# A change to a kernel

A Trainium2 kernel in Tile for eight cores. Each change is traced through the code before it is run; then its result is given, and at the end why.

## The inputs

From the reference program:

~~~python
D_MODEL = 1024
BATCH = 1
SEQ = 1024
DEPTH = 1
D_MIX = D_MODEL
D_SSM = D_MIX // 2
SSM_GROUP = 16
N_SSM_GROUPS = D_SSM // SSM_GROUP
SSM_STATE = 64
N_DIR = 2
D_FOURIER = D_MIX - D_SSM
N_FOURIER_HEADS = 4
FOURIER_HEAD_DIM = D_FOURIER // N_FOURIER_HEADS
D_FF = 2816
CONV_WIDTH = 3
RMS_EPS = 1e-6
DT_MIN = 1e-3
DT_MAX = 1e-1
kernel_name = "hymba_style_s5_fnet_convffn_encoder"
_drawn_inputs = setup_float32
def setup_float32(seed: int = 0) -> dict:
    key = jax.random.key(0)
    ks = jax.random.split(key, 24)
    f32 = jnp.float32
    G, P, H = N_SSM_GROUPS, SSM_STATE, SSM_GROUP
    def nrm(k, shape, scale):
        return jax.random.normal(k, shape, f32) * scale
    x = jax.random.normal(ks[0], (BATCH, SEQ, D_MODEL), f32)
    g_mix = 1.0 + nrm(ks[1], (DEPTH, D_MODEL), 0.02)
    w_in = nrm(ks[2], (DEPTH, D_MODEL, D_MIX), D_MODEL ** -0.5)
    ssm_lam_re = -0.5 * jnp.exp(nrm(ks[3], (DEPTH, N_DIR, G, P), 0.05))
    n_idx = jnp.arange(P, dtype=f32)
    ssm_lam_im = math.pi * n_idx + nrm(ks[4], (DEPTH, N_DIR, G, P), 0.01)
    ssm_log_dt = jax.random.uniform(ks[5], (DEPTH, N_DIR, G), f32,
                                    math.log(DT_MIN), math.log(DT_MAX))
    b_scale = (2.0 * H) ** -0.5
    ssm_b_re = nrm(ks[6], (DEPTH, N_DIR, G, P, H), b_scale)
    ssm_b_im = nrm(ks[7], (DEPTH, N_DIR, G, P, H), b_scale)
    c_scale = P ** -0.5
    ssm_c_re = nrm(ks[8], (DEPTH, N_DIR, G, H, P), c_scale)
    ssm_c_im = nrm(ks[9], (DEPTH, N_DIR, G, H, P), c_scale)
    ssm_d = nrm(ks[10], (DEPTH, D_SSM), 1.0)
    w_glu = nrm(ks[11], (DEPTH, D_SSM, D_SSM), D_SSM ** -0.5)
    b_glu = nrm(ks[12], (DEPTH, D_SSM), 0.02)
    w_fourier = nrm(ks[13], (DEPTH, N_FOURIER_HEADS, FOURIER_HEAD_DIM, FOURIER_HEAD_DIM),
                    FOURIER_HEAD_DIM ** -0.5)
    w_out = nrm(ks[14], (DEPTH, D_MIX, D_MODEL), D_MIX ** -0.5)
    g_ffn = 1.0 + nrm(ks[15], (DEPTH, D_MODEL), 0.02)
    w_up = nrm(ks[16], (DEPTH, D_MODEL, 2 * D_FF), D_MODEL ** -0.5)
    conv_w = nrm(ks[17], (DEPTH, CONV_WIDTH, 2 * D_FF), CONV_WIDTH ** -0.5)
    conv_b = nrm(ks[18], (DEPTH, 2 * D_FF), 0.02)
    w_down = nrm(ks[19], (DEPTH, D_FF, D_MODEL), D_FF ** -0.5)
    g_final = 1.0 + nrm(ks[20], (D_MODEL,), 0.02)
    return {
        "x": x, "g_mix": g_mix, "w_in": w_in,
        "ssm_lam_re": ssm_lam_re, "ssm_lam_im": ssm_lam_im, "ssm_log_dt": ssm_log_dt,
        "ssm_b_re": ssm_b_re, "ssm_b_im": ssm_b_im, "ssm_c_re": ssm_c_re, "ssm_c_im": ssm_c_im,
        "ssm_d": ssm_d, "w_glu": w_glu, "b_glu": b_glu, "w_fourier": w_fourier,
        "w_out": w_out, "g_ffn": g_ffn, "w_up": w_up, "conv_w": conv_w, "conv_b": conv_b,
        "w_down": w_down, "g_final": g_final,
    }
def setup_float32(seed=0):
    import zlib
    import numpy as np
    out = dict(_drawn_inputs(seed))
    spreads = {}
    factors = {'g_mix': 4.707,
     'ssm_lam_re': 8.0,
     'b_glu': 8.0,
     'g_ffn': 4.033,
     'conv_b': 4.046,
     'g_final': 2.95}
    for name, (base, spread) in spreads.items():
        noise = np.random.default_rng([zlib.crc32(name.encode()), seed]).standard_normal(out[name].shape)
        drawn = base * np.exp(spread * noise) if base else spread * noise
        out[name] = __import__('jax').numpy.asarray(drawn.astype(out[name].dtype))
    for name, factor in factors.items():
        out[name] = (out[name] * factor).astype(out[name].dtype)
    return out
def setup_inputs():
    return {k: jnp.asarray(v).astype(jnp.bfloat16) for k, v in setup_float32(0).items()}
~~~

## The kernel

This version passes the check below. Parts that the changes do not touch are left out, as marked.

~~~python
import contextlib
import math
import ml_dtypes
import numpy as np
import concourse.bass as bass
from concourse import mybir
from concourse.libnrt import get_dma_mask_from_physical
from concourse.replica_groups import PhysicalAddress, logical_to_physical_core_id
AF = mybir.ActivationFunctionType
ALU = mybir.AluOpType
BF = mybir.dt.bfloat16
F32 = mybir.dt.float32
ALL = ("core_a", "core_b", "hbm")
GROUPS = [list(range(8))]
TWO_PI = 2.0 * math.pi
NFF = 11
UPG = ((0, 2), (2, 5), (5, 7), (7, 9), (9, 11))
NOWN = 4
NEARLY = 2
EPS = 1e-6
MAGIC = 12582912.0
TURN = 2.0 * math.pi * (1 - 1e-6)
C_ID, C_CC, C_SC, C_IOTA = 0, 128, 256, 384
C_END = 512
NK = 257
def input_shard_spec():
    return {
        "ssm_lam_re": (None, None, ALL, None),
        "ssm_lam_im": (None, None, ALL, None),
        "ssm_log_dt": (None, None, ALL),
        "ssm_b_re": (None, None, ALL, None, None),
        "ssm_b_im": (None, None, ALL, None, None),
        "ssm_c_re": (None, None, ALL, None, None),
        "ssm_c_im": (None, None, ALL, None, None),
        "ssm_d": (None, ALL),
    }
# ... lines 37 to 53 left out
def _route(arm, rank):
    base = arm.logical - arm.logical % 8
    dst = logical_to_physical_core_id(base + rank)
    return PhysicalAddress.from_phys(dst), get_dma_mask_from_physical(arm.pa.phys, dst)
def kernel(tc, ins, outs):
    nc = tc.nc
    V, S, G, T = nc.vector, nc.scalar, nc.gpsimd, nc.tensor
    out = outs[0]
    c_np, cs_np, ed_np = _constants()
    cst_d = nc.inline_tensor(c_np, "cst")
# ... lines 64 to 67 left out
    with tc.sbuf_pool(name="wp", bufs=1) as wp, tc.psum_pool(name="ps", bufs=8) as pp:
        def ps(shape, dt=F32):
            return pp.tile(shape, dt, tag="b", name="b")
        sp = wp
        def sb(shape, dt, name, pool=None):
            return (pool or sp).tile(shape, dt, name=name, tag=name)
# ... lines 74 to 76 left out
        cst = sb([128, C_END], BF, "cst_sb", wp)
        gfin = sb([128, 1024], BF, "gfin", wp)
# ... lines 79 to 92 left out
        hg = sb([128, 8, 130], BF, "hg", wp)
        hn = sb([128, 8, 130], BF, "hn", wp)
        hp = sb([128, 8, 130], BF, "hp", wp)
        sq = sb([128, 8, 130], BF, "sq", wp)
        mhalf = sb([128, 8], F32, "mhalf", wp)
        dum = sb([128, 2], F32, "dum", wp)
        epst = sb([128, 1], F32, "epst", wp)
        ident = cst[:, C_ID : C_ID + 128]
        with tc.sbuf_pool(name="fp", bufs=1) as fp:
            sp = fp
            ET = mybir.EngineType
# ... lines 104 to 113 left out
            def load_in(e, k, c):
                e.dma_start(out=wv[k // 4][:] if c else win[:, k : k + 4, :], in_=w_in[:, k : k + 4, c : c + 512])
# ... lines 116 to 121 left out
            S.activation(dum[:, 0:1], dum[:, 1:2], AF.Exp)
            nc.sync.dma_start(out=cst[:], in_=cst_d[:, :])
            nc.sync.dma_start(
                out=pst[0:4, :].rearrange("g (d p) -> g d p", d=2),
                in_=ins["ssm_lam_re"][0].rearrange("d g p -> g d p"),
            )
            wf = sb([128, 4, 128], BF, "wf")
            gmx = sb([128, 8], BF, "gmx")
            pg = sb([8, 128], BF, "pg")
# ... lines 131 to 134 left out
            for ri, nm in enumerate(("ssm_b_re", "ssm_b_im")):
                for d in range(2):
# ... lines 137 to 139 left out
                    )
            nc.sync.dma_start(out=wf[:], in_=ins["w_fourier"][0].rearrange("g p c -> p g c"))
            cstg = sb([64, 2, 2, 64], BF, "cstg")
            for ri, nm in enumerate(("ssm_c_re", "ssm_c_im")):
# ... lines 144 to 150 left out
            rep16 = sb([16, 8, 16], BF, "rep16")
            dcol = sb([128, 4], F32, "dcol")
            G.dma_start(out=dc1[:], in_=ins["ssm_d"][0].rearrange("(g h) -> h g", h=16))
            dk = sb([128, 4, 128], BF, "dk")
            cs = sb([128, 8, 2 * NK], BF, "cs")
            vB = sb([128, 128], BF, "vB")
# ... lines 157 to 176 left out
            def load_small(n):
                for _ in range(n):
                    o, i = small.pop(0)
                    nc.sync.dma_start(out=o, in_=i)
            wu = ins["w_up"][0].rearrange("(k p) (b s c) -> s p b k c", p=128, b=2, s=2)
            wd = ins["w_down"][0].rearrange("(s t p) c -> s t p c", s=2, p=128)
            def load_up(n, q):
                a, b = UPG[n]
                nc.sync.dma_start(
                    out=wup[n][:, q],
                    in_=wu[bass.ds(half, 1), :, q, :, 128 * a : 128 * b].rearrange("s p k c -> (s p) k c"),
                )
# ... lines 189 to 198 left out
            CW = [sb([128, 4, 17, 16], BF, f"CW{r}") for r in range(2)]
# ... lines 200 to 202 left out
            NQ = 9
# ... lines 204 to 208 left out
            sndv = sb([128, 8, 128], BF, "sndv")
            G.tensor_copy(rep16[:], cst[0:16, C_ID : C_ID + 16].unsqueeze(1).to_broadcast([16, 8, 16]))
            w_ps = ps([128, 128])
            def keep_warm(n):
                for _ in range(n):
                    T.matmul(w_ps[:], ones[:], ones[:], start=True, stop=True)
            keep_warm(38)
            V.tensor_copy(
                pst[64:68, :].rearrange("g (d p) -> g d p", d=2),
                ld4[64:68, :].unsqueeze(2).to_broadcast([4, 2, 64]),
            )
            pps = ps([128, 128], BF)
            T.transpose(pps[:], pst[:], ident)
            keep_warm(6)
            pg_ps = ps([128, 8], BF)
            T.transpose(pg_ps[:], pg[:], cst[0:8, C_ID : C_ID + 8])
            xt_ps = [ps([128, 4, 128], BF) for _ in range(2)]
            for k in range(8):
                T.transpose(xt_ps[k // 4][:, k % 4, :], xown[:, 128 * k : 128 * k + 128], ident)
            prm = sb([128, 3, 4], F32, "prm")
            V.tensor_copy(prm[:], pps[:, 0:96].rearrange("p (k c) -> p k c", k=3)[:, :, 0:4])
            dc_ps = ps([128, 4])
            T.matmul(dc_ps[:], rep16[:].rearrange("a b c -> a (b c)"), dc1[:], start=True, stop=True)
            xT = [sb([128, 4, 128], BF, f"xT{h}") for h in range(2)]
            dt = sb([128, 4], F32, "dt")
# ... lines 234 to 240 left out
            V.tensor_add(den[:], lsq[:, 0], lsq[:, 1])
            qio = cst[:, C_IOTA : C_IOTA + NQ].unsqueeze(2).to_broadcast([128, NQ, 4])
            aq = sb([128, NQ, 4], F32, "aq")
            V.tensor_scalar_mul(ab[:, 1, :], ab[:, 1, :], 1.0 / TWO_PI)
# ... lines 245 to 260 left out
            V.tensor_mul(li[:], lam, den[:].unsqueeze(1).to_broadcast([128, 2, 4]))
            V.tensor_scalar(rd[:], th[:], MAGIC, MAGIC, ALU.add, ALU.subtract)
            V.tensor_sub(th[:], th[:], rd[:])
            S.activation(sc[:], th[:], AF.Sin, scale=TURN)
            rot = sb([128, 2, 4, 128], F32, "rot")
            kk = sb([128, 4, 128], F32, "kk")
            cio = cst[:, C_IOTA : C_IOTA + 128].unsqueeze(1).to_broadcast([128, 4, 128])
            rdec = sb([128, 4, 128], F32, "rdec")
            G.tensor_scalar_mul(hid[:], ident, 0.5)
            G.tensor_copy(rdec[:], eq[:, 8, :].unsqueeze(2).to_broadcast([128, 4, 128]))
            G.memset(rdec[:, :, 0:1], 0.0)
            G.tensor_scalar(rinv[:], ss[:], 1.0 / 1024, EPS, ALU.mult, ALU.add)
            G.tensor_tensor(rinv[:], rinv[:], mhalf[:, 0:1], ALU.pow)
            G.tensor_mul(rot[:, 1], cio, th[:, 1, 8, :].unsqueeze(2).to_broadcast([128, 4, 128]))
            V.tensor_scalar(kk[:], rot[:, 1], MAGIC, MAGIC, ALU.add, ALU.subtract)
            pw = sb([128, 2, NQ, 4], F32, "pw")
            V.tensor_mul(pw[:], sc[:], eq[:].unsqueeze(1).to_broadcast([128, 2, NQ, 4]))
            CO = [sb([128, 4, 8, 16], BF, f"CO{r}") for r in range(2)]
            SQ = [128, 4, NQ, 16]
            m1c = sb([128, 2, 4, 144], BF, "m1c")
            m2c = sb([128, 2, 4, 144], BF, "m2c")
            def bc_c(ri):
                return cc[:, ri].unsqueeze(2).to_broadcast(SQ)
            def bc_q(ri):
                return pw[:, ri].rearrange("p q g -> p g q").unsqueeze(3).to_broadcast(SQ)
            def v9(m):
                return m.rearrange("p g (j h) -> p g j h", h=16)
            nn = sb([128, 2, 4], F32, "nn")
            V.tensor_scalar_add(nn[:, 0], pw[:, 0, 1], -1.0)
            V.tensor_copy(nn[:, 1], pw[:, 1, 1])
            pwb = sb([128, 2, 8, 4], F32, "pwb")
            V.tensor_copy(pwb[0:64], pw[0:64, :, 7::-1, :])
            V.tensor_copy(pwb[64:128], pw[64:128, :, 0:8, :])
            q1 = sb([128, 2, 4], F32, "q1")
            q2 = sb([128, 2, 4], F32, "q2")
            V.tensor_mul(q1[:], nn[:], li[:, 0].unsqueeze(1).to_broadcast([128, 2, 4]))
            V.tensor_mul(q2[:], nn[:], li[:, 1].unsqueeze(1).to_broadcast([128, 2, 4]))
            qq = sb([128, 2, 4], F32, "qq")
            V.tensor_add(qq[:, 0], q1[:, 0], q2[:, 1])
            V.tensor_sub(qq[:, 1], q1[:, 1], q2[:, 0])
            b1 = sb([128, 2, 4, 16], F32, "b1")
            b2 = sb([128, 2, 4, 16], F32, "b2")
            BSH = [128, 2, 4, 16]
            V.tensor_mul(b1[:], bst[:], qq[:, 0].unsqueeze(2).unsqueeze(1).to_broadcast(BSH))
            V.tensor_mul(b2[:], bst[:], qq[:, 1].unsqueeze(2).unsqueeze(1).to_broadcast(BSH))
            bb = sb([128, 2, 4, 16], F32, "bb")
            V.tensor_sub(bb[:, 0], b1[:, 0], b2[:, 1])
            V.tensor_add(bb[:, 1], b1[:, 1], b2[:, 0])
            keep_warm(3)
            u0_ps = ps([128, 512])
            for k in range(8):
                T.matmul(u0_ps[:], xT[k // 4][:, k % 4, :], win[:, k, :], start=k == 0, stop=k == 7)
            c_ps = ps([128, 2, 64], BF)
            for ri in range(2):
                T.transpose(
                    c_ps[:, ri, :], cstg[:, ri].rearrange("q d p -> q (d p)"), cst[0:64, C_ID : C_ID + 64]
                )
            cc = sb([128, 2, 4, 16], F32, "cc")
            S.activation(sndu[:].rearrange("t s f -> t (s f)"), u0_ps[:], AF.Identity, scale=rinv[:])
            S.copy(wv[1][0:1, 0, 0:1], sndu[0:1, 0, 0:1])
            S.copy(cc[:].rearrange("p r g h -> p r (g h)"), c_ps[:])
            load_in(nc.sync, 4, 512)
            nc.sync.dma_start(out=cs[:], in_=cs_d[:, :, :])
# ... lines 324 to 326 left out
            with tc.collective(replica_groups=GROUPS, shared_outs=[utok[:], pq[:]], sems=2) as a2a:
                def exchange(n, dst, src):
                    inc = a2a.remote_dma_broadcast_einops(
                        dst[:], src[:], remote_sem=a2a.sems[n], rearrange="R (P Q) S F -> S (R P) Q F",
                        sizes={"Q": 8},
                    )
                    a2a.wait_inc(a2a.sems[n], inc, acquire=[dst[:]])
                exchange(0, utok, sndu)
                tc.no_sync_barrier()
                man = tc.manual_schedule(engines={ET.PE, ET.DVE, ET.Activation, ET.Pool, ET.SP})
                man.__enter__()
                S.copy(dcol[:], dc_ps[:])
                for g in range(4):
                    S.activation(dk[:, g, :], ident, AF.Copy, scale=dcol[:, g : g + 1])
                G.tensor_sub(rot[:, 1], rot[:, 1], kk[:])
                S.copy(bbp[:, 0, :, 112:128], bb[:, 0])
                S.mul(bbp[:, 1, :, 112:128], bb[:, 1], -1.0)
                rt = sb([128, 2, 4, 128], BF, "rt")
                S.activation(rt[:, 1], rot[:, 1], AF.Sin, scale=TURN)
                S.activation(rot[:, 0], rot[:, 1], AF.Abs)
                S.activation(rt[:, 0], rot[:, 0], AF.Sin, scale=-TURN, bias=hpi[:])
                BL = [sb([128, 4, 128], BF, f"BL{r}") for r in range(2)]
                m1 = [sb([128, 4, 128], BF, f"m1{r}") for r in range(2)]
                m2 = [sb([128, 4, 128], BF, f"m2{r}") for r in range(2)]
                SH = [128, 4, 8, 16]
                def bc_b(ri):
                    return bb[:, ri].unsqueeze(2).to_broadcast(SH)
                def bc_p(ri):
                    return pwb[:, ri].rearrange("p j g -> p g j").unsqueeze(3).to_broadcast(SH)
                def v4(m):
                    return m[:].rearrange("p g (j h) -> p g j h", h=16)
                G.tensor_mul(v4(m2[1]), bc_b(1), bc_p(0))
                V.tensor_mul(v4(m1[0]), bc_b(0), bc_p(0))
                V.tensor_mul(v4(m2[0]), bc_b(1), bc_p(1))
                V.tensor_sub(BL[0][:], m1[0][:], m2[0][:])
                utg = sb([128, 4, 8, 16], BF, "utg")
                V.tensor_copy(utg[:], utok[:].rearrange("c j (g h) -> c g j h", h=16))
                V.tensor_mul(v4(m1[1]), bc_b(0), bc_p(1))
                V.tensor_add(BL[1][:], m1[1][:], m2[1][:])
                ab_ps = [ps([128, 4, 2, 64]) for _ in range(2)]
                AB = sb([128, 4, 2, 2, 64], BF, "AB")
                for n, c in ((0, C_CC), (1, C_SC)):
                    T.matmul(
                        ab_ps[n][:].rearrange("p g s c -> p (g s c)"), cst[:, c : c + 128],
                        wf[:].rearrange("p g c -> p (g c)"), start=True, stop=True,
                    )
                vt_ps = ps([128, 4, 128])
                def project_v(h):
                    for k in range(4):
                        for g in range(4):
                            T.matmul(
                                vt_ps[:, g, :], wv[h][:, k, 128 * g : 128 * g + 128], xT[h][:, k, :],
                                start=h == 0 and k == 0 and g == 0, stop=h == 1 and k == 3, skip_group_check=True,
                            )
                project_v(0)
                bt_ps = [ps([128, 4, 128], BF) for _ in range(2)]
                BT = [sb([128, 4, 128], BF, f"BT{r}") for r in range(2)]
                u_ps = ps([128, 4, 128], BF)
                U = sb([128, 4, 128], BF, "U")
                for g in range(4):
                    T.transpose(bt_ps[0][:, g, :], BL[0][:, g, :], ident)
                S.copy(BT[0][:], bt_ps[0][:])
                for g in range(4):
                    T.transpose(u_ps[:, g, :], utg[:, g].rearrange("c j h -> c (j h)"), ident)
                V.tensor_copy(U[:], u_ps[:])
                for g in range(4):
                    T.transpose(bt_ps[1][:, g, :], BL[1][:, g, :], ident)
                S.copy(BT[1][:], bt_ps[1][:])
                G.tensor_mul(v9(m2c[:, 0]), bc_c(1), bc_q(1))
                G.tensor_mul(v9(m2c[:, 1]), bc_c(1), bc_q(0))
                V.tensor_mul(v9(m1c[:, 0]), bc_c(0), bc_q(0))
                V.tensor_mul(v9(m1c[:, 1]), bc_c(0), bc_q(1))
                e_ps = [ps([128, 4, 128]) for _ in range(2)]
                E = [sb([128, 4, 128], BF, f"E{r}") for r in range(2)]
                for ri in range(2):
                    for g in range(4):
                        T.matmul(e_ps[ri][0:64, g, :], BT[ri][:, g, 0:64], U[:, g, :], start=True, stop=True)
                        T.matmul(e_ps[ri][64:128, g, :], BT[ri][:, g, 64:128], U[:, g, ::-1], start=True, stop=True)
                    S.copy(E[ri][:], e_ps[ri][:])
                def taps(e, ri):
                    o = ALU.add if ri else ALU.subtract
                    e.tensor_tensor(CW[ri][0:64, :, 8:17, :], v9(m1c[:, ri])[0:64], v9(m2c[:, ri])[0:64], o)
                    e.tensor_tensor(CW[ri][64:128, :, 8::-1, :], v9(m1c[:, ri])[64:128], v9(m2c[:, ri])[64:128], o)
                def taps_out(e, ri):
                    e(CO[ri][0:64], CW[ri][0:64, :, 9:17, :])
                    e(CO[ri][64:128], CW[ri][64:128, :, 0:8, :])
                taps(G, 1)
                taps_out(G.tensor_copy, 1)
                cosT, sinT = rt[:, 0], rt[:, 1]
                t1 = [sb([128, 4, 128], BF, f"t1{i}") for i in range(4)]
                zin = [sb([128, 4, 128], BF, f"zin{r}") for r in range(2)]
                Z = [sb([128, 4, 128], BF, f"Z{r}") for r in range(2)]
                def scan(ri):
                    V.tensor_tensor_scan(
                        Z[ri][:].rearrange("p g c -> p (g c)"),
                        rdec[:].rearrange("p g c -> p (g c)"),
                        zin[ri][:].rearrange("p g c -> p (g c)"),
                        0.0,
                        ALU.mult,
                        ALU.add,
                    )
                V.tensor_mul(t1[0][:], E[0][:], cosT)
                V.tensor_mul(t1[2][:], E[0][:], sinT)
                V.tensor_mul(t1[1][:], E[1][:], sinT)
                V.tensor_mul(t1[3][:], E[1][:], cosT)
                V.tensor_add(zin[0][:], t1[0][:], t1[1][:])
                V.tensor_sub(zin[1][:], t1[2][:], t1[3][:])
                scan(0)
                taps(V, 0)
                for n in range(2):
                    S.copy(AB[:, :, :, n, :], ab_ps[n][:])
                project_v(1)
                vT = sb([128, 4, 128], BF, "vT")
                S.copy(vT[:], vt_ps[:])
                v_ps = [ps([128, 4, 128]) for _ in range(2)]
                for g in range(4):
                    T.matmul(
                        v_ps[g // 2][:, 2 * (g % 2) : 2 * (g % 2) + 2, :], vT[:, g, :],
                        AB[:, g].rearrange("p s n c -> p (s n c)"), start=g % 2 == 0, stop=g % 2 == 1,
                        skip_group_check=True,
                    )
                for n in range(2):
                    S.activation(sndv[:, 4 * n : 4 * n + 4, :], v_ps[n][:], AF.Identity, scale=rinv[:])
                k_ps = ps([128, 4, 128])
                def kernel(ri):
                    for j in range(8):
                        a = 7 - j
                        for g in range(4):
                            T.matmul(
                                k_ps[:, g, :], bbp[:, ri, g, 16 * a : 16 * a + 128],
                                CW[ri][:, g, 1 + a : 9 + a, :].rearrange("p q h -> p (q h)"),
                                start=False, stop=ri == 0 and j == 7, skip_group_check=True,
                            )
                for g in range(4):
                    T.matmul(k_ps[:, g, :], ident, dk[:, g, :], start=g == 0, stop=False, skip_group_check=True)
                kernel(1)
                wo = ins["w_out"][0].rearrange("(h p k) c -> h p k c", h=2, k=4)
                S.copy(wout[0:1, 4, 0:1], sndv[0:1, 4, 0:1])
                for h in (1, 0):
                    nc.sync.dma_start(out=wout[:, 4 * h : 4 * h + 4], in_=wo[h])
                    load_small(4 if h else len(small))
                S.activation(dum[:, 0:1], rt[:, 0, 0, 0:1], AF.Gelu_apprx_tanh)
                man.__exit__(None, None, None)
# ... lines 470 to 477 left out
            X = [sb([128, 4, 128], BF, f"X{r}") for r in range(2)]
            for ri in range(2):
                S.copy(X[ri][0:64, :, 0:1], zero[0:64, :].unsqueeze(2))
                S.copy(X[ri][64:128, :, 127:128], zero[64:128, :].unsqueeze(2))
            def chunk_state(e, ri, d):
                a, b = w1[2 * ri], w1[2 * ri + 1]
                o = ALU.subtract if ri else ALU.add
                if d == 0:
                    e.tensor_tensor(X[ri][0:64, :, 1:128], a[0:64, :, 0:127], b[0:64, :, 0:127], o)
                else:
                    e.tensor_tensor(X[ri][64:128, :, 0:127], a[64:128, :, 126::-1], b[64:128, :, 126::-1], o)
            V.tensor_mul(w1[1][:], Z[1][:], sinT)
            chunk_state(G, 0, 1)
            V.tensor_mul(w1[2][:], Z[1][:], cosT)
            chunk_state(V, 0, 0)
            chunk_state(V, 1, 0)
            chunk_state(V, 1, 1)
            kernel(0)
            KM = sb([128, 4, 128], BF, "KM")
            S.copy(KM[:], k_ps[:])
            taps_out(S.copy, 0)
            quarter = [[ps([64, NK]) for _ in range(2)] for _ in range(2)]
            def fourier(n, odd):
                for j in range(odd, 8, 2):
                    T.matmul(
                        quarter[n][odd][:], pq[:, j, 64 * n : 64 * n + 64], cs[:, j, NK * n : NK * n + NK],
                        start=j == odd, stop=j == odd + 6,
                    )
            fourier(0, 0)
            fourier(0, 1)
            fourier(1, 0)
            y_ps = ps([128, 4, 128])
            for g in range(4):
                T.matmul(
                    y_ps[:, g, :], U[:, g, :], KM[:, g, :], start=g == 0, stop=False, skip_group_check=True
                )
            for ri in range(2):
                for g in range(4):
                    T.matmul(
                        y_ps[:, g, :], X[ri][:, g, :], CO[ri][:, g].rearrange("p j h -> p (j h)"),
                        start=False, stop=ri == 1, skip_group_check=True,
                    )
            fourier(1, 1)
            fsd = [sb([64, 2, NK], BF, f"fsd{n}") for n in range(2)]
            fod = [sb([64, NK], BF, f"fod{n}") for n in range(2)]
            def combine(n):
                S.copy(fod[n][:], quarter[n][1][:])
                V.tensor_add(fsd[n][:, 0, :], quarter[n][0][:], fod[n][:])
                V.tensor_sub(fsd[n][:, 1, :], quarter[n][0][:], fod[n][:])
            combine(0)
            Zt = hn[:].rearrange("p a b -> p (a b)")[:, 0:512].rearrange("p (j g h) -> p j g h", j=8, g=4)
            S.activation(
                Zt.rearrange("c j g h -> c g j h"),
                y_ps[:].rearrange("c g (j h) -> c g j h", h=16),
                AF.Gelu_apprx_tanh,
            )
            z_ps = [ps([64, 4, 128]) for _ in range(2)]
            for j in (0, 7, 1, 2, 3, 4, 5, 6):
                T.matmul(
                    z_ps[j // 4][:, j % 4, :], Zt[:, j].rearrange("c g h -> c (g h)"), hid[:], start=True, stop=True
                )
            zo = zz[:, :, 1:129].rearrange("p r (c j) -> p r c j", j=8)
            S.copy(zz[:, 1:8, 0:1], z_ps[1][:, 3, 15:127:16].unsqueeze(2))
            S.copy(zz[:, 0:7, 129:130], z_ps[0][:, 0, 16:128:16].unsqueeze(2))
            V.tensor_copy(zo[:, :, :, 0:4], z_ps[0][:].rearrange("p j (r c) -> p r c j", c=16))
            S.copy(zo[:, :, :, 4:8], z_ps[1][:].rearrange("p j (r c) -> p r c j", c=16))
            combine(1)
            S.mul(bgh[:], bgl[:], 0.5)
            fy = yf[:].rearrange("p (h b r) i -> p h b r i", h=2, b=2)
            for h in range(2):
                V.tensor_sub(
                    fy[:, h, 0, :, 1:129], fsd[0][:, h, 0:256].rearrange("p (r i) -> p r i", i=128),
                    fsd[1][:, h, 0:256].rearrange("p (r i) -> p r i", i=128),
                )
                V.tensor_add(
                    fy[:, 1 - h, 1, :, 1:129], fsd[0][:, h, 256:0:-1].rearrange("p (r i) -> p r i", i=128),
                    fsd[1][:, h, 256:0:-1].rearrange("p (r i) -> p r i", i=128),
                )
            V.tensor_copy(yf[:, 1:8, 0:1], yf[:, 0:7, 128:129])
            V.tensor_copy(yf[:, 0:7, 129:130], yf[:, 1:8, 1:2])
            V.tensor_copy(wup[0][0:1, 0, 0, 0:1], yf[0:1, 0, 1:2])
            for n in range(2):
                for q in range(2):
                    load_up(n, q)
            man.__exit__(None, None, None)
            tc.no_sync_barrier()
            vps = ps([128, 96], BF)
            T.transpose(vps[:], vB[0:96, :], cst[0:96, C_ID : C_ID + 96])
            V.tensor_copy(vec[:], vps[:])
            with tc.collective(replica_groups=GROUPS, shared_outs=[fP[:], zP[:]], sems=2) as cc:
                for n, (dst, src) in enumerate(((zP, zz), (fP, yf))):
                    inc = cc.remote_dma_broadcast_einops(
                        dst[:], src[:], remote_sem=cc.sems[n], rearrange="R (P Q) S F -> S (R P) Q F",
                        sizes={"Q": 4},
                    )
                    cc.wait_inc(cc.sems[n], inc.ins.remote_sem_inc() if hasattr(inc, "ins") else inc, acquire=[dst[:]])
        with tc.sbuf_pool(name="lp", bufs=1, reuse_waits="tile") as lp:
            wdn = []
            def load_dn(t):
                nc.sync.dma_start(out=wdn[t][:], in_=wd[bass.ds(half, 1), t].rearrange("s p c -> (s p) c"))
            for t in range(NFF):
                wdn.append(sb([128, 1024], BF, f"wdn{t}", lp))
            load_dn(0)
            gal = sb([128, 8, 513], F32, "gal", lp)
            man = tc.manual_schedule(engines={ET.PE, ET.Activation, ET.DVE})
            man.__enter__()
            hb = [ps([128, 3, 130]) for _ in range(3)]
            def hps(m):
                return hb[m // 3][:, m % 3, :]
            for m in range(8):
                T.matmul(
                    hps(m), xh[:, 128 * m : 128 * m + 128], hsel[:], start=m % 3 == 0, stop=False,
                    skip_group_check=True,
                )
                T.matmul(
                    hps(m)[:, 1:129], xown[:, 128 * m : 128 * m + 128], ident, start=False, stop=False,
                    skip_group_check=True,
                )
            w2_ps = ps([128, 512])
            def keep_warm2(n):
                for _ in range(n):
                    T.matmul(w2_ps[:, 0:128], ones[:], ones[:], start=True, stop=True)
            def up_mm(o, i, b, src):
                n = next(n for n, g in enumerate(UPG) if i < g[1])
                w = 128 * (i - UPG[n][0])
                for k in range(8):
                    T.matmul(o, wup[n][:, b, k, w : w + 128], src[:, k, :], start=k == 0, stop=k == 7)
            for m in range(4):
                g_ps = ps([128, 130])
                for k in range(4):
                    T.matmul(g_ps[:], wglu[:, k, m:512:4], zP[:, k, :], start=k == 0, stop=k == 3)
                S.activation(gt[:, m, :], g_ps[:], AF.Tanh, bias=bgh[:, m : m + 1], scale=1.0)
                V.scalar_tensor_tensor(zg[:, m], gt[:, m], 1.0, zP[:, m], ALU.add, ALU.mult)
            for k in range(4):
                for m in range(8):
                    T.matmul(
                        hps(m), wout[:, 4 + k, 128 * m : 128 * m + 128], fP[:, k, :], start=False, stop=False,
                        skip_group_check=True,
                    )
            S.activation(dum[:, 0:1], gt[:, 3, 0:1], AF.Sqrt, scale=0.0)
            s_ps = ps([128, 130])
            def sums(b):
                for m in range(3 * b, min(3 * b + 3, 8)):
                    T.matmul(s_ps[:], ones[:], sq[:, m, :], start=m == 0, stop=m == 7)
            for b in range(3):
                m0, m1 = 3 * b, min(3 * b + 3, 8)
                for k in range(4):
                    for m in range(m0, m1):
                        T.matmul(
                            hps(m), wout[:, k, 128 * m : 128 * m + 128], zg[:, k, :], start=False, stop=k == 3,
                            skip_group_check=True,
                        )
                S.activation(sq[:, m0:m1, :], hb[b][:, 0 : m1 - m0, :], AF.Square)
# ... lines 631 to 637 left out
            for i in range(NEARLY):
                u_p = ps([128, 2, 130])
                for b in range(2):
                    up_mm(u_p[:, b, :], i, b, hg)
                early.append(u_p)
            rbf = sb([128, 130], F32, "rbf", wp)
            rbs = sb([128, 130], BF, "rbs", wp)
            S.activation(rbf[:], s_ps[:], AF.Sqrt, bias=epst[:], scale=1.0 / 1024)
            with nc.allow_low_precision("row scales enter the normalised tokens in bf16"):
                V.reciprocal(rbs[:], rbf[:])
            S.activation(dum[:, 0:1], rbf[:, 0:1], AF.Gelu_apprx_tanh)
            for q in range(4):
                V.tensor_mul(
                    hn[:, 2 * q : 2 * q + 2, :], hg[:, 2 * q : 2 * q + 2, :],
                    rbs[:].unsqueeze(1).to_broadcast([128, 2, 130]),
                )
            V.tensor_copy(wdn[1][0:1, 0:1], hn[0:1, 7, 0:1])
            for b in range(3):
                m0, m1 = 3 * b, min(3 * b + 3, 8)
                S.copy(hT[:, m0:m1, :], hb[b][:, 0 : m1 - m0, :])
            man.__exit__(None, None, None)
            dn = iter(range(1, NFF))
            load_dn(next(dn))
            for n in range(2, len(UPG)):
                for q in range(2):
                    load_up(n, q)
                for _ in range(2):
                    load_dn(next(dn))
            for t in dn:
                load_dn(t)
            nc.sync.dma_start(out=gfin[:], in_=ins["g_final"].rearrange("(o d) -> o d", o=1).to_broadcast([128, 1024]))
            def to_peer(cc, dst, src):
                for arm in tc.SwitchCoreId([mybir.EngineType.Pool], n=128):
                    pa, mask = _route(arm, (arm.logical % 8) ^ 1)
                    cc.remote_dma(
                        dst, src, remote_sem=cc.sems[0], pid=pa.pnc, routing_id=pa.rid, dma_engine_mask=mask
                    )
                cc.wait_inc(cc.sems[0], 16, acquire=[dst])
            with tc.collective(
                replica_groups=GROUPS, shared_outs=[hp[:]], sems=1, alternate_barrier_sems=True
            ) as cc:
                to_peer(cc, hp[:], hn[:])
            man = tc.manual_schedule(engines={ET.PE})
            man.__enter__()
            op = lp
            oa = ps([128, 512])
            o_ps = [ps([128, 512]) for _ in range(2)]
            def residual(o, h, a, b):
                for m in range(a, b):
                    T.matmul(
                        o[:, 128 * (m - a) : 128 * (m - a) + 128], hT[:, m, 1:129], ident,
                        start=m == a, stop=False, skip_group_check=True,
                    )
            ps_out = sb([128, 1024], BF, "ps_out", lp)
            ps_in = sb([128, 1024], BF, "ps_in", lp)
            def up(i, src, own, defer=False):
                us = []
                for b in range(2):
                    if own and i < NEARLY:
                        u = op.tile([128, 130], F32, tag="us", name="us", bufs=4)
                        V.tensor_mul(u[:], early[i][:, b, :], rbs[:])
                    else:
                        u = ps([128, 130])
                        up_mm(u[:], i, b, src)
                    us.append(u)
                cv = [op.tile([128, 128], F32, tag=f"cv{b}", name=f"cv{b}", bufs=3) for b in range(2)]
                ga = op.tile([128, 128], F32, tag="ga", name="ga", bufs=3)
                if own:
                    hh = op.tile([128, 128], BF, name=f"ho{i}")
                else:
                    hh = op.tile([128, 128], BF, tag="hh", name="hh", bufs=5)
                for b in range(2):
                    t = i + 11 * b
                    S.activation(
                        cv[b][:], us[b][:, 1:129], AF.Identity,
                        bias=vec[:, 66 + t : 67 + t], scale=vec[:, 22 + t : 23 + t],
                    )
                for c, o in ((0, 0), (2, 44)):
                    for b in range(2):
                        t = i + 11 * b + o
                        V.scalar_tensor_tensor(
                            cv[b][:], us[b][:, c : c + 128], vec[:, t : t + 1], cv[b][:], ALU.mult, ALU.add
                        )
                def fin():
                    S.activation(ga[:], cv[0][:], AF.Gelu_apprx_tanh)
                    (G if i < NOWN or NOWN + 1 < i < NFF - 1 and own else V).tensor_mul(hh[:], ga[:], cv[1][:])
                if defer:
                    return hh, fin
                fin()
                return hh
            def down(hh, i, o, a, b, first=False, last=False):
                T.matmul(o[:], hh[:], wdn[i][:, a:b], start=first, stop=last, skip_group_check=True)
            ho, hq = {}, {}
            def down_a(i, last=False):
                down(ho[i], i, oa, 0, 512, last=last)
            def down_peer(i):
                for h in range(2):
                    down(hq[i], i, o_ps[h], 512 * h, 512 * h + 512, i == 0, i == NFF - 1)
            for i in range(NOWN):
                ho[i] = up(i, hn, True)
            for i in range(NFF):
                hq[i] = up(i, hp, False)
                if i == 0:
# ... lines 741 to 745 left out
            for i in range(2):
                ho[NOWN + i] = up(NOWN + i, hn, True)
                for j in ((NFF - 3,), (NFF - 2, NFF - 1))[i]:
                    down_peer(j)
            S.copy(ps_out[:, 0:512], o_ps[0][:])
            V.tensor_copy(ps_out[:, 512:1024], o_ps[1][:])
            man.__exit__(None, None, None)
            with tc.collective(
                replica_groups=GROUPS, shared_outs=[ps_in[:]], sems=1, alternate_barrier_sems=True
            ) as cc:
                to_peer(cc, ps_in[:], ps_out[:])
            man = tc.manual_schedule(engines={ET.PE, ET.Activation, ET.DVE})
            man.__enter__()
            fin = None
            for i in range(NOWN + 2, NFF):
                ho[i], nxt = up(i, hn, True, defer=True)
                if fin:
                    fin()
                fin = nxt
                down_a(i - 2)
            fin()
            S.activation(dum[:, 0:1], ho[NFF - 1][:, 0:1], AF.Sqrt, scale=0.0)
            og0 = op.tile([128, 256], F32, name="og0")
            ogc = op.tile([128, 128], F32, name="ogc")
            ogd = op.tile([128, 129], F32, name="ogd")
            fs = op.tile([128, 3], F32, name="fs")
            ms = op.tile([128, 2], F32, name="ms")
            jf = op.tile([128, 512], BF, name="jf")
            oc, od = ps([128, 256]), ps([128, 256])
            def add_peer(o, a, b):
                T.matmul(o[:], ident, ps_in[:, a:b], start=False, stop=False, skip_group_check=True)
            def half(o, n, a, b, dst):
                S.activation(jf[:, 0 : b - a], o[:], AF.Square, scale=1.0 / 32, accum_out=fs[:, n : n + 1])
                V.tensor_mul(dst.bitcast(BF), o[:], gfin[:, a:b])
            def down_c(a, b, last=False):
                for i in range(a, b):
                    down(ho[i], i, oc, 512, 768, last=last)
            def down_d(a, b, last=False):
                for i in range(a, b):
                    down(ho[i], i, od, 768, 1024, last=last)
# ... lines 786 to 788 left out
            add_peer(oa, 0, 512)
            down_a(NFF - 2)
            down_a(NFF - 1, True)
            half(oa, 0, 0, 512, og0[:])
            down_c(4, NFF - 1)
            add_peer(oc, 512, 768)
            down_c(NFF - 1, NFF, True)
            half(oc, 1, 512, 768, ogc[:])
            V.scalar_tensor_tensor(ms[:, 0:1], fs[:, 0:1], EPS, fs[:, 1:2], ALU.add, ALU.add)
            add_peer(od, 768, 1024)
            down_d(0, NFF - 1)
            down_d(NFF - 1, NFF, True)
            half(od, 2, 768, 1024, ogd[:, 0:128])
            fr = ogd[:, 128:129]
# ... lines 803 to 805 left out
            with tc.collective(
                replica_groups=GROUPS, shared_outs=[gal[:]], sems=7, alternate_barrier_sems=True
            ) as cc:
                for arm in tc.SwitchCoreId([ET.Pool, ET.SP, ET.DVE], n=128):
# ... lines 810 to 818 left out
                    else:
                        cc.wait_entry_barrier(synchronizes=[gal[:]])
                        for q in range(8):
                            row = op.tile([128, 1024], BF, name=f"row{q}")
# ... lines 823 to 833 left out
~~~

## The check

Each version is built for the chip and then run in the instruction-level simulator with its race detector on. The run must end, and the outputs must be finite and agree with the reference within bounds. A version can fail by a data race, a semaphore race, a deadlock, NaN or inf, wrong values, a read of memory that it has not written, or a refusal by the build. The simulator fills memory that was never written with NaN and refuses most reads of bytes that still belong to an earlier tile. Tile gives a tile its slot at its first write; tiles of one tag take their slots in the order in which the code first writes them, while other ready work may be reordered; a deadlock over slots is found when the kernel is built.

## Change 1, to the kernel above

~~~diff
--- before.py
+++ after.py
@@ -272,7 +272,6 @@
             G.tensor_scalar(rinv[:], ss[:], 1.0 / 1024, EPS, ALU.mult, ALU.add)
             G.tensor_tensor(rinv[:], rinv[:], mhalf[:, 0:1], ALU.pow)
             G.tensor_mul(rot[:, 1], cio, th[:, 1, 8, :].unsqueeze(2).to_broadcast([128, 4, 128]))
-            V.tensor_scalar(kk[:], rot[:, 1], MAGIC, MAGIC, ALU.add, ALU.subtract)
             pw = sb([128, 2, NQ, 4], F32, "pw")
             V.tensor_mul(pw[:], sc[:], eq[:].unsqueeze(1).to_broadcast([128, 2, NQ, 4]))
             CO = [sb([128, 4, 8, 16], BF, f"CO{r}") for r in range(2)]
@@ -298,6 +297,7 @@
             qq = sb([128, 2, 4], F32, "qq")
             V.tensor_add(qq[:, 0], q1[:, 0], q2[:, 1])
             V.tensor_sub(qq[:, 1], q1[:, 1], q2[:, 0])
+            V.tensor_scalar(kk[:], rot[:, 1], MAGIC, MAGIC, ALU.add, ALU.subtract)
             b1 = sb([128, 2, 4, 16], F32, "b1")
             b2 = sb([128, 2, 4, 16], F32, "b2")
             BSH = [128, 2, 4, 16]
@@ -336,8 +336,15 @@
                 man = tc.manual_schedule(engines={ET.PE, ET.DVE, ET.Activation, ET.Pool, ET.SP})
                 man.__enter__()
                 S.copy(dcol[:], dc_ps[:])
-                for g in range(4):
-                    S.activation(dk[:, g, :], ident, AF.Copy, scale=dcol[:, g : g + 1])
+                ab_ps = [ps([128, 4, 2, 64]) for _ in range(2)]
+                AB = sb([128, 4, 2, 2, 64], BF, "AB")
+                for n, c in ((0, C_CC), (1, C_SC)):
+                    T.matmul(
+                        ab_ps[n][:].rearrange("p g s c -> p (g s c)"), cst[:, c : c + 128],
+                        wf[:].rearrange("p g c -> p (g c)"), start=True, stop=True,
+                    )
+                    S.copy(AB[:, :, :, n, :], ab_ps[n][:])
+                keep_warm(6)
                 G.tensor_sub(rot[:, 1], rot[:, 1], kk[:])
                 S.copy(bbp[:, 0, :, 112:128], bb[:, 0])
                 S.mul(bbp[:, 1, :, 112:128], bb[:, 1], -1.0)
@@ -363,13 +370,6 @@
                 V.tensor_copy(utg[:], utok[:].rearrange("c j (g h) -> c g j h", h=16))
                 V.tensor_mul(v4(m1[1]), bc_b(0), bc_p(1))
                 V.tensor_add(BL[1][:], m1[1][:], m2[1][:])
-                ab_ps = [ps([128, 4, 2, 64]) for _ in range(2)]
-                AB = sb([128, 4, 2, 2, 64], BF, "AB")
-                for n, c in ((0, C_CC), (1, C_SC)):
-                    T.matmul(
-                        ab_ps[n][:].rearrange("p g s c -> p (g s c)"), cst[:, c : c + 128],
-                        wf[:].rearrange("p g c -> p (g c)"), start=True, stop=True,
-                    )
                 vt_ps = ps([128, 4, 128])
                 def project_v(h):
                     for k in range(4):
@@ -411,7 +411,6 @@
                     e(CO[ri][0:64], CW[ri][0:64, :, 9:17, :])
                     e(CO[ri][64:128], CW[ri][64:128, :, 0:8, :])
                 taps(G, 1)
-                taps_out(G.tensor_copy, 1)
                 cosT, sinT = rt[:, 0], rt[:, 1]
                 t1 = [sb([128, 4, 128], BF, f"t1{i}") for i in range(4)]
                 zin = [sb([128, 4, 128], BF, f"zin{r}") for r in range(2)]
@@ -433,11 +432,12 @@
                 V.tensor_sub(zin[1][:], t1[2][:], t1[3][:])
                 scan(0)
                 taps(V, 0)
-                for n in range(2):
-                    S.copy(AB[:, :, :, n, :], ab_ps[n][:])
                 project_v(1)
                 vT = sb([128, 4, 128], BF, "vT")
-                S.copy(vT[:], vt_ps[:])
+                for g in range(4):
+                    if g == 2:
+                        S.copy(vT[:], vt_ps[:])
+                    S.activation(dk[:, g, :], ident, AF.Copy, scale=dcol[:, g : g + 1])
                 v_ps = [ps([128, 4, 128]) for _ in range(2)]
                 for g in range(4):
                     T.matmul(
@@ -492,6 +492,7 @@
             chunk_state(V, 0, 0)
             chunk_state(V, 1, 0)
             chunk_state(V, 1, 1)
+            taps_out(S.copy, 1)
             kernel(0)
             KM = sb([128, 4, 128], BF, "KM")
             S.copy(KM[:], k_ps[:])
@@ -556,7 +557,7 @@
             V.tensor_copy(yf[:, 1:8, 0:1], yf[:, 0:7, 128:129])
             V.tensor_copy(yf[:, 0:7, 129:130], yf[:, 1:8, 1:2])
             V.tensor_copy(wup[0][0:1, 0, 0, 0:1], yf[0:1, 0, 1:2])
-            for n in range(2):
+            for n in range(3):
                 for q in range(2):
                     load_up(n, q)
             man.__exit__(None, None, None)
@@ -577,7 +578,6 @@
                 nc.sync.dma_start(out=wdn[t][:], in_=wd[bass.ds(half, 1), t].rearrange("s p c -> (s p) c"))
             for t in range(NFF):
                 wdn.append(sb([128, 1024], BF, f"wdn{t}", lp))
-            load_dn(0)
             gal = sb([128, 8, 513], F32, "gal", lp)
             man = tc.manual_schedule(engines={ET.PE, ET.Activation, ET.DVE})
             man.__enter__()
@@ -651,17 +651,19 @@
                     hn[:, 2 * q : 2 * q + 2, :], hg[:, 2 * q : 2 * q + 2, :],
                     rbs[:].unsqueeze(1).to_broadcast([128, 2, 130]),
                 )
-            V.tensor_copy(wdn[1][0:1, 0:1], hn[0:1, 7, 0:1])
+            V.tensor_copy(gfin[0:1, 0:1], hn[0:1, 7, 0:1])
+            V.tensor_copy(wdn[0][0:1, 0:1], hn[0:1, 7, 0:1])
             for b in range(3):
                 m0, m1 = 3 * b, min(3 * b + 3, 8)
                 S.copy(hT[:, m0:m1, :], hb[b][:, 0 : m1 - m0, :])
             man.__exit__(None, None, None)
-            dn = iter(range(1, NFF))
+            dn = iter(range(NFF))
             load_dn(next(dn))
-            for n in range(2, len(UPG)):
+            load_dn(next(dn))
+            for n in range(3, len(UPG)):
                 for q in range(2):
                     load_up(n, q)
-                for _ in range(2):
+                for _ in range(3):
                     load_dn(next(dn))
             for t in dn:
                 load_dn(t)
~~~

### Trace

1. The diff, in order.
 - Hunks 1 and 2: the DVE write of `kk` moves from just after `G.tensor_mul(rot[:, 1], ...)` to just after the `qq` subtraction.
 - Hunk 3: the four `dk` activations leave the head of the manual region. The `ab_ps` matmuls and both `AB` copies take their place, followed by `keep_warm(6)` on `w_ps` (PSUM tag "b", 8 slots).
 - Hunk 4: the old `ab_ps`/`AB` block goes.
 - Hunk 5: `taps_out(G.tensor_copy, 1)` goes.
 - Hunk 6: the old `AB` copies go, and the `dk` activations are interleaved with the `vT` copy.
 - Hunk 7: `taps_out(S.copy, 1)` appears before `kernel(0)`.
 - Hunk 8: `load_up` runs for n = 0, 1, 2 in the early place.
 - Hunk 9: the early `load_dn(0)` goes.
 - Hunk 10: the gate element moves from `wdn[1]` to `gfin` and `wdn[0]`; the counts of late loads change.

2. `kk`. Its input is written by `G.tensor_mul(rot[:, 1], cio, ...)`, which still comes earlier in the code. Its reader is `G.tensor_sub(rot[:, 1], rot[:, 1], kk[:])`, inside the manual region. Could that subtraction overwrite `rot[:, 1]` before `kk` has read it? The new `kk` line precedes `exchange(0, utok, sndu)` and `tc.no_sync_barrier()`, so the read of `rot[:, 1]` and the write of `kk` are both recorded before the subtraction. Tile therefore holds the subtraction for them. The lines crossed (`pw`, `nn`, `pwb`, `q1`, `q2`, `qq`) name neither `rot` nor `kk`.

3. PSUM slots around the moved `ab_ps`. First writes in code order in the printed lines are `w_ps`, `pps`, `pg_ps`, `xt_ps[0]`, `xt_ps[1]`, `dc_ps`, `u0_ps`, `c_ps`: eight tiles. `ab_ps[0]` is the ninth. The new `keep_warm(6)` keeps `w_ps` alive past both `ab_ps` tiles. Does `ab_ps[0]` then need the slot of `w_ps`, whose last writer comes behind it on PE? That would be a cycle if slots were handed out in strict rotation. They come from a pool of free slots, and the kernel shows it: `oa` and `o_ps` stay live over long runs of `u = ps([128, 130])`, far more than eight tiles. The slots of `pps`, `pg_ps` and `xt_ps` fall free when copies written before the region finish. At the ninth tile the live ones are at most `w_ps`, `dc_ps`, and briefly `u0_ps` and `c_ps`. The two `ab_ps` tiles make six. No cycle forms.

4. The later slot count, with `ab_ps` released early: `vt_ps`, `bt_ps[0]`, `u_ps`, `bt_ps[1]`, `e_ps[0]`, `e_ps[1]` are six. Before the change, `ab_ps` made the same place eight. `w_ps` ends at `keep_warm(6)`, ahead of `vt_ps` on PE. Then `v_ps` (two) and `k_ps` come after the `bt_ps` and `u_ps` copies. Pressure falls there.

5. Engine order at the region's head. PE: matmul n=0, matmul n=1, then six `T.matmul(w_ps[:], ones[:], ones[:], start=True, stop=True)`. ACT: `dcol`, `AB` n=0, `AB` n=1, `bbp`. The `AB` copies wait for PE matmuls, and those need only `cst` and `wf`, whose loads stand above the region. Neither matmul needs anything that ACT writes later in the region. Matmul n=1 writes another tile, so another bank, while ACT reads `ab_ps[0]`; the Trainium skill's PSUM page makes a shared bank × quadrant the hazard, and live tiles here do not share a bank. `w_ps` has no reader at all, so `keep_warm(6)` can meet no other engine. The output is 512 fp32 columns (4·2·64), one bank, unchanged.

6. `AB` contents. n=0 writes `AB[:, :, :, 0, :]`, n=1 writes `AB[:, :, :, 1, :]`. Reader: `AB[:, g].rearrange("p s n c -> p (s n c)")` in the `v_ps` matmuls, later still. Every byte is written under the same name, only earlier. `AB` and `ab_ps` are now created above their first use, and the removed block leaves no earlier use of either name.

7. `dk`. The loop at the new place runs g=0: dk0; g=1: dk1; g=2: `vT` copy, dk2; g=3: dk3. `vT` is copied once, and all four slices are filled. `dcol` is written at the head of the region. Readers: `T.matmul(k_ps[:, g, :], ident, dk[:, g, :], ...)`, after the `v_ps` matmuls. ACT then goes on to `sndv`, which waits for `v_ps`, which waits for `vT`, which is already ahead of it on ACT. Could PE stand at `k_ps` waiting for dk3 while ACT waits for PE? ACT passes dk3 before any `sndv` wait, and the `vT` copy waits only for `project_v(1)`, which precedes on PE. The chain runs one way.

8. `CO[1]`. `taps(G, 1)` still writes `CW[1][0:64, :, 8:17]` and `CW[1][64:128, :, 8::-1]`. The copies read `9:17` on the lower half and `0:8` on the upper, all inside what was written. `S.copy(out, in)` takes the same argument order as `G.tensor_copy`, and `taps_out(S.copy, 0)` already has this form on these shapes. The only printed readers of `CO[1]` are the `y_ps` matmuls with ri=1, after `fourier(1, 0)`, well behind the new line. ACT does the CO1 copies before `KM`; they wait for Pool only, so `KM` waiting on `kernel(0)` closes no loop. `kernel(1)` reads `CW`, not `CO`, and is unaffected.

9. Weight loads. Early: n = 0, 1, 2 times q = 0, 1. Late: `range(3, 5)` gives n = 3, 4. All five groups of `UPG` are loaded once. `wdn`: `iter(range(11))`; two `next` calls give 0 and 1, n=3 gives 2, 3, 4, n=4 gives 5, 6, 7, and the tail gives 8, 9, 10. Eleven loads, each once, and no exhausted iterator.

10. Does `wup[2]` exist at the early call, in memory not shared with a live tile? The creating lines are left out. In the printed code `load_up` indexes `wup[n]` with both 0 and 1 in the same place, and no printed line of the `lp` pool makes a `wup`. `wup[2]` is first needed at i=5 in `up`. Whatever its address, Tile records the DMA as its write, with ordinary waits.

11. The gates. `V.tensor_copy(gfin[0:1, 0:1], hn[0:1, 7, 0:1])` is bf16 to bf16 in SBUF, one element. The `gfin` DMA covers all [128, 1024] afterwards, ordered as a write after a write, before `half` reads it. `wdn[0]` gets the same treatment from `load_dn(0)`. Is there a stale element if a load overtook the gate? The DMA is recorded after the gate, so it waits for DVE. `wdn[1]` now has no gate, as `wdn[2]` and later had none; an earlier issue is harmless because its first write waits, tile by tile, for old `fp` tiles (`reuse_waits="tile"`).

12. First write of `wdn[0]` by DVE in the manual region: could it wait on something behind it? It waits for accesses to `fp` tiles, all in code above the `lp` pool, so nothing later in the manual order. `down_a(0)` and `down_peer(0)` read `wdn[0]` after its DMA in code order. No read loses its writer through the removed early load.

13. Weighing. No step left a fault. The riskiest new access is the late `keep_warm(6)` on `w_ps`, since it stretches a PSUM slot across the ninth tile; the free slots of `pps`, `pg_ps` and `xt_ps` close it. Next is the unseen creation of `wup[2]`. The change reorders work and loads while every value keeps its writer ahead of its readers, so a pass is forecast.

Verdict before the run: it passes the check (chance of passing: 89 in 100).

### Result

The version passed the check.

## Why change 1 passed

A near version read memory that it had not written, or went out of bounds:

~~~text
concourse.bass_interp.WorkerFailure: Worker process crashed during simulation: 1 (exit code 1), 2 (exit code 1), 3 (exit code 1), 4 (exit code 1), 6 (exit code 1), 7 (exit code 1), 8 (exit code 1)
Worker 1 raised RuntimeError: Attempt to read data for sbuf tensor dk_173 (id: 50) accessed memory that's uninitialized
(The other workers' errors are in this exception's `raised`, and on stderr.)
~~~

From that version to this one:

~~~diff
--- before.py
+++ after.py
@@ -438,5 +438,5 @@
                     if g == 2:
                         S.copy(vT[:], vt_ps[:])
-                        S.activation(dk[:, g, :], ident, AF.Copy, scale=dcol[:, g : g + 1])
+                    S.activation(dk[:, g, :], ident, AF.Copy, scale=dcol[:, g : g + 1])
                 v_ps = [ps([128, 4, 128]) for _ in range(2)]
                 for g in range(4):
~~~

The place that could most easily have broken is the `dk` loop in its new home. Its indentation decides whether all four slices of `dk` are filled before `T.matmul(k_ps[:, g, :], ident, dk[:, g, :], ...)` reads them for g = 0 to 3. In this version `S.activation(dk[:, g, :], ident, AF.Copy, scale=dcol[:, g : g + 1])` stands at loop level, outside `if g == 2:`. It runs four times, and only the `vT` copy is conditional.

In the near version the same line is indented under `if g == 2:`. Only `dk[:, 2, :]` is written, so the first matmul, at g = 0, reads a slice that has no writer. The message names exactly this tile: "sbuf tensor dk_173 ... accessed memory that's uninitialized". It does not name the reading instruction; the printed reader is the `k_ps` loop.

The rule comes from the check and the message: a matmul's read of never-written bytes, as here of `dk`, is refused. The other moves keep each writer ahead of its readers. `AB` is filled for n = 0 and 1 before the `v_ps` matmuls, `CO[1]` before the `y_ps` matmuls, and every `wup` and `wdn` group is loaded once.

On a chip. No chip run of this version is shown, and a pass in the simulator leaves that open.

The trace in hindsight. The forecast was right. Step 7 decided it: it ran the loop trip by trip and found "all four slices are filled", the very point on which the near version fails. Step 3's slot argument was partly a guess: the copy out of `pg_ps` and the reads of `xt_ps` are in left-out lines; the build's success settles that no slot cycle arose. Step 10 rested on the left-out creation of `wup`; the pass settles that `wup[2]` is writable at the early place. Recounted: 11 `wdn` loads as 2 + 3 + 3 + 3, five `wup` groups, and 4·2·64 = 512 columns all hold.

To carry over. When a per-slice write is moved into a loop that also holds a conditional statement, run each trip by its indentation and check that every slice the later reader indexes has been written.
